# A change to a kernel

A Trainium2 kernel in raw Bass. Each change is traced through the code before it is run; then its result is given, and at the end why.

## The inputs

From the reference program:

~~~python
D_MODEL = 1024
BATCH = 1
SEQ = 512
DEPTH = 2
N_MIXERS = 2
GDN_HEADS = 8
GDN_DK = 128
GDN_DV = 128
GDN_CONV = 4
GDN_CHUNK = 64
GDN_IN = 2 * GDN_HEADS * GDN_DK + 2 * GDN_HEADS * GDN_DV + 2 * GDN_HEADS
DSA_HEADS = 16
DSA_QK_DIM = 64
DSA_V_DIM = 64
DSA_Q_LORA = 256
DSA_KV_LORA = 256
IDX_HEADS = 8
IDX_DIM = 64
TOPK_MAX = 256
Q_BLOCK = 128
DSA_IN = DSA_Q_LORA + DSA_KV_LORA + IDX_DIM + IDX_HEADS
FFN_HIDDEN = -(-8 * D_MODEL // (3 * 256)) * 256
NORM_EPS = 1e-6
L2_EPS = 1e-6
kernel_name = "hybrid_gdn_dsa_sandwich_adaln_trunk"
~~~

The reference program's inputs, by name, type and shape:

~~~text
x: float32 [1, 512, 1024]
c: float32 [1, 1024]
ada_w: float32 [2, 1024, 6144]
ada_b: float32 [2, 6144]
norm_g: float32 [2, 4, 1024]
ffn_w_in: float32 [2, 1024, 5632]
ffn_w_out: float32 [2, 2816, 1024]
gdn_w_in: float32 [1, 1024, 4112]
gdn_conv_w: float32 [1, 4, 3072]
gdn_a_log: float32 [1, 8]
gdn_dt_bias: float32 [1, 8]
gdn_norm_g: float32 [1, 128]
gdn_w_out: float32 [1, 1024, 1024]
dsa_w_in: float32 [1, 1024, 584]
dsa_q_norm_g: float32 [1, 256]
dsa_kv_norm_g: float32 [1, 256]
dsa_w_uq: float32 [1, 256, 1024]
dsa_w_uk: float32 [1, 16, 64, 256]
dsa_w_uv: float32 [1, 16, 256, 64]
dsa_w_qidx: float32 [1, 256, 512]
dsa_kidx_ln_g: float32 [1, 64]
dsa_kidx_ln_b: float32 [1, 64]
dsa_w_out: float32 [1, 1024, 1024]
~~~

## The kernel

This version passes the check below. Parts that the changes do not touch are left out, as marked.

~~~python
from contextlib import ExitStack
import concourse.bass as bass
from concourse import mybir
F32 = mybir.dt.float32
F32R = mybir.dt.float32r
ALU = mybir.AluOpType
ACT = mybir.ActivationFunctionType
AX_X = mybir.AxisListType.X
P = 128
BIG = 1.0e30
TAKEN = -3.0e38
EPS = 1e-6
class Chain:
    def __init__(self, eng, sem):
        self.eng, self.sem, self.n, self.turns = eng, sem, 0, None
# ... lines 16 to 43 left out
def over_heads(square, n=4):
    return square.unsqueeze(1).to_broadcast([P, n, square.shape[-1]])
def along(cols, m=P):
    return cols.unsqueeze(2).to_broadcast([P, cols.shape[-1], m])
def build_trunk(nc, x, c, ada_w, ada_b, norm_g, ffn_w_in, ffn_w_out,
# ... lines 49 to 51 left out
    _, S, D = x.shape
    DC = D // P
    NB = S // P
# ... lines 55 to 76 left out
    with ExitStack() as ctx:
        place = [(nc.sbuf_base + 31) // 32 * 32]
        def fixed(name, shape, dt=F32, at=None):
            size = 4
            for n in shape[1:]:
                size *= n
            size = (size + 31) // 32 * 32
            if at is None:
                at = place[0]
                place[0] += size
                assert place[0] <= nc.sbuf_usable_end, name
            t = nc.alloc_sbuf_tensor_at(name, shape, dt, offset=at)
            return t
# ... lines 90 to 100 left out
        ident = fixed("ident", [P, P])
# ... lines 102 to 105 left out
        half = fixed("half", [P, 64])
        VEC = DC + 8 * DC + 1 + 2 * LC
        vec_t = fixed("vec_t", [P, VEC])
# ... lines 109 to 112 left out
        mod = fixed("mod", [P, 96])
        c_act = fixed("c_act", [P, DC])
        coef = fixed("coef", [P, 2, 4, DC])
# ... lines 116 to 119 left out
        x_t = fixed("x_t", [P, NB, D])
        eu = fixed("eu", [P, NB * H, P], at=x_at)
        small_at = place[0]
        diag = fixed("diag", [P, NB, P])
        tmp = fixed("tmp", [P, 3, S])
        var = fixed("var", [P, 32])
        rinv = fixed("rinv", [P, 32])
        row_var = fixed("row_var", [P, 2, NB])
        row_rinv = fixed("row_rinv", [P, 2, NB])
        row_stat = fixed("row_stat", [P, 2, NB, 2])
        ada_acc = fixed("ada_acc", [P, 512])
        h_base = place[0]
        h_hi = fixed("h_hi", [P, DC, S], F32R)
        h_lo = fixed("h_lo", [P, DC, S], F32R)
        ada_base = place[0]
        ada_in = [fixed(f"ada_in{i}", [P, 4, 512]) for i in range(2)]
        phase = place[0]
        pre = Region(phase)
        row_vec = pre("row_vec", [VEC, P])
        row_bias = pre("row_bias", [96, P])
        row_conv = pre("row_conv", [96, P])
        early_slab = {j: [pre(f"early_slab{j}{i}", [P, 4, 512]) for i in range(2)] for j in (2, 3)}
# ... lines 142 to 147 stand in the diff
        z_t = fixed("z_t", [P, H, S], at=ada_base)
        xq = fixed("xq", [P, NB * H, 64], at=qkv_at + 8192)
        lt_at = gdn.at
# ... lines 151 to 235 left out
        ps = ctx.enter_context(nc.psum_tensor("ps", [P, 8, S], F32))
        sems = {}
        def sem(name):
            if name not in sems:
                sems[name] = ctx.enter_context(nc.semaphore(name))
            return sems[name]
        raw_in = [sem(f"raw_in{i}") for i in range(2)]
        vec_in, x_in = sem("vec_in"), sem("x_in")
        hi_done, lo_done, tile_done = sem("hi_done"), sem("lo_done"), sem("tile_done")
# ... lines 245 to 251 left out
        def f32(t):
            return t.bitcast(F32)
# ... lines 254 to 257 left out
        def shift(layer, k, d):
            at = layer * 48 + k * DC + d
            return mod[:, at:at + 1]
        SQ_BASE = [0, 2]
        def load_quad(sp, q, src_a, src_b, kc=8):
# ... lines 263 to 289 left out
        def act_split(act, q, s, kc=8, src=None, dst=None, free=None):
            act.wait_ge(raw_in[s // 2], q * 16 + 16)
            if free is not None:
                act.wait_ge(*free)
            elif not (isinstance(q, int) and q == 0):
                act.wait_ge(tile_done, q * 4 + s - 3)
            nc.scalar.activation(split_tile(w_hi, s, kc) if dst is None else dst(w_hi),
                                 raw_tile(s, kc) if src is None else src, ACT.Copy).then_inc(hi_done, 1)
        def split(eng, ops, q, s, kc=8, src=None, dst=None):
            eng.wait_ge(hi_done, q * 4 + s + 1)
            lo, hi = (split_tile(w, s, kc) if dst is None else dst(w) for w in (w_lo, w_hi))
            ops.tensor_tensor(lo, raw_tile(s, kc) if src is None else src, f32(hi),
                              ALU.subtract).then_inc(lo_done, 1)
        def dve_split(dve, q, s, kc=8, src=None, dst=None):
            split(dve, nc.vector, q, s, kc, src, dst)
        def pe_tile(pe, q, s, r_hi, r_lo, kc=8, before=None, ready=None, to=None):
            pe.wait_ge(lo_done, q * 4 + s + 1)
# ... lines 307 to 317 left out
        def pe_first_tokens(pe, q):
            part = slice(0, 2 * P)
            for s in range(2):
                pe.wait_ge(hi_done, q * 4 + s + 1)
                hi = split_tile(w_hi, s)
                for k in range(DC):
                    nc.tensor.matmul(ps[:, s, part], hi[:, k, :], h_hi[:, k, part], start=k == 0, stop=False,
                                     skip_group_check=True)
                    nc.tensor.matmul(ps[:, s, part], hi[:, k, :], h_lo[:, k, part], start=False, stop=False,
                                     skip_group_check=True)
        def pe_last_tokens(pe, q, m):
            part, h = slice(2 * P, 4 * P), OUT_H[m]
            for s in range(2):
                pe.wait_ge(lo_done, q * 4 + s + 1)
                hi, lo = split_tile(w_hi, s), split_tile(w_lo, s)
                for k in range(DC):
                    if s == 0:
                        pe.wait_ge(sem("h_rounded"), 8 * h + 7 + (k >= 4))
                    nc.tensor.matmul(ps[:, s, part], hi[:, k, :], h_hi[:, k, part], start=False, stop=False,
                                     skip_group_check=True)
                    if k < DC - 1:
                        nc.tensor.matmul(ps[:, s, :], lo[:, k, :], h_hi[:, k, :], start=False, stop=False,
                                         skip_group_check=True)
            for s in range(2):
                hi, lo = split_tile(w_hi, s), split_tile(w_lo, s)
                for k in range(DC):
                    if s == 0:
                        pe.wait_ge(sem("h_made"), 8 * h + 7 + (k >= 4))
                    nc.tensor.matmul(ps[:, s, part], hi[:, k, :], h_lo[:, k, part], start=False, stop=False,
                                     skip_group_check=True)
                nc.tensor.matmul(ps[:, s, :], lo[:, DC - 1, :], h_hi[:, DC - 1, :], start=False, stop=True,
# ... lines 349 to 355 stand in the diff
            def product(s, k):
                hi, lo = split_tile(w_hi, s)[:, k, :], split_tile(w_lo, s)[:, k, :]
                nc.tensor.matmul(ps[:, s, :], hi, r_hi[:, k, :], start=k == 0, stop=False)
                nc.tensor.matmul(ps[:, s, :], hi, r_lo[:, k, :], start=False, stop=False)
                return nc.tensor.matmul(ps[:, s, :], lo, r_hi[:, k, :], start=False, stop=k == DC - 1)
# ... lines 361 to 366 stand in the diff
            if middle:
                middle()
            for s in range(4):
# ... lines 370 to 373 left out
                last.then_inc(tile_done, 1)
                if after:
                    after(s)
# ... lines 377 to 383 stand in the diff
                if isinstance(j, int) and j < 4:
                    dve.wait_ge(slab_here(j)[b], (16, 32, 32, 32)[j])
                else:
                    dve.wait_ge(ada_late[b], j * 16 - 48)
            for k in (quarter % 2 * 2, quarter % 2 * 2 + 1):
                cc = c_act[:, 4 * b + k:4 * b + k + 1]
                if b == 0 and k == 0:
                    ins = nc.vector.tensor_scalar(ada_sum(j)[:, :], slab_place(j)[b][:, k, :], cc, None, ALU.mult)
                else:
                    ins = nc.vector.scalar_tensor_tensor(ada_sum(j)[:, :], slab_place(j)[b][:, k, :], cc,
                                                         ada_sum(j)[:, :], ALU.mult, ALU.add)
                if k == 3:
                    ins.then_inc(ada_used, 1)
                    dve.wait_ge(ada_used, ada_turn(j) * 2 + b + 1)
                else:
                    ch(ins)
        def dve_ada_beside(dve, ch, j, s, first=None):
            if s == 1 and not (isinstance(j, int) and j == first):
                dve_ada_out(dve, ch, j - 1)
            for quarter in ((), (0,), (1,), (2, 3))[s]:
# ... lines 404 to 417 stand in the diff
            for k in ks:
                m = layer * 48 + (1, 2, 4, 5)[k] * DC
                g0 = DC + (layer * 4 + k) * DC
                ch(nc.vector.scalar_tensor_tensor(coef[:, layer, k, d0:d1], mod[:, m + d0:m + d1], 1.0,
                                                  vec_t[:, g0 + d0:g0 + d1], ALU.add, ALU.mult))
# ... lines 423 to 435 left out
        def dve_var(dve, n, width=D):
            dve.wait_ge(sem("stat_made"), n + 1)
            nc.vector.tensor_scalar(var[:, 0:NB], ps[:, 4, 0:NB * P:P], 1.0 / width, EPS,
                                    ALU.mult, ALU.add).then_inc(sem("row_made"), 1)
            dve.wait_ge(sem("row_root"), 1 + 16 + n + 1)
            nc.vector.tensor_tensor(diag[:, :, :], over_heads(ident[:, :]), along(rinv[:, 0:NB]),
                                    ALU.mult).then_inc(sem("x_diag"), 1)
        def pool_root(pool, n):
            pool.wait_ge(sem("row_made"), 1 + 16 + n + 1)
            nc.gpsimd.tensor_tensor(rinv[:, 0:NB], var[:, 0:NB], half[:, 0:NB], ALU.pow)\
                .then_inc(sem("row_root"), 1)
        def pe_bcast(pe, n):
            pe.wait_ge(sem("x_diag"), diag_no(1, NB - 1) + n + 1)
# ... lines 449 to 502 stand in the diff
        OUT_H = [2, 3, 5]
        OUT_NORM = [(0, 2), (1, 0), (1, 2)]
        OUT_K = [DC, PARTS[2], DC, PARTS[2]]
        def load_out(sp, q, w, kc):
            w = rows(w)
            for q_at, k0 in ((q, 0), (q + 1, 4)):
                n = min(4, kc - k0) // 2
                if n == 1:
                    for side in range(2):
                        sp.wait_ge(lo_done, q_at * 4 - 2 + side)
# ... lines 513 to 540 left out
        def dve_cdiag(dve, m, tile, layer):
            nc.vector.tensor_tensor(tile, over_heads(ident[:, :], DC), along(coef[:, layer, 1 + 2 * (m % 2), :]),
                                    ALU.mult).then_inc(sem("x_diag"), 1)
        def pe_cb(pe, m, bank0):
            src = CDIAG[m].rearrange("p (a b) n -> p a (b n)", a=2)
            pe.wait_ge(sem("x_diag"), 2 if m == 0 else diag_no(m - 1, NB - 1) + 1 if m == 1 else diag_no(m - 1, -1))
            for j in range(2):
                last = nc.tensor.matmul(ps[:, bank0 + j, :], ones[:, :], src[:, j, :], start=True, stop=True)
            last.then_inc(sem("h_mm"), 1)
        def act_cb(act, m, bank0):
            act.wait_ge(sem("h_mm"), DC + 1 if m == 0 else turn_no(m - 1, 3, 1) + 1)
# ... lines 552 to 565 left out
        def pe_turn_x(pe, m, b):
            pe.wait_ge(sem("x_diag"), diag_no(m, b))
            if b >= 2:
                pe.wait_ge(sem("h_made"), 8 * OUT_H[m] + 2 * (b - 2) + 2)
            for g in range(2):
# ... lines 571 to 576 left out
                last.then_inc(sem("h_mm"), 1)
        def pe_out(pe, m, q, kc, s_hi, s_lo, ready=None, free=None):
            late = LATE[m]
            for b in range(NB):
                if b >= 2 and m % 2:
                    pe.wait_ge(sem("y_added"), 8 * (m // 2) + 2 * (b - 2) + 2)
                elif b >= 2:
                    pe.wait_ge(sem("row_sq"), sq_no(m, b - 2, 0) + 2)
# ... lines 585 to 587 left out
                def product(k, j):
                    hi, lo = (w_hi[:, k, :], w_lo[:, k, :]) if k < 4 else (late[0][:, k - 4, :], late[1][:, k - 4, :])
                    cols, toks, to = slice(j * S, (j + 1) * S), slice(b * P, (b + 1) * P), 2 * (b % 2) + j
# ... lines 591 to 593 left out
                for k in range(4):
                    if b == 0:
                        pe.wait_ge(lo_done, 4 * q + k + 1)
# ... lines 597 to 604 left out
                for j in range(2):
                    for k in range(4, kc):
                        if b == 0:
                            per = 4 // (kc - 4)
                            pe.wait_ge(lo_done, 4 * q + 4 + (k - 4) * per + (per if per == 1 else j + 1))
# ... lines 610 to 622 left out
        def act_out(act, m, nxt):
            layer, k = OUT_NORM[m] if m < 3 else (0, 0)
            def affine(dst, b, d):
                return nc.scalar.activation(dst[:, d, b * P:(b + 1) * P], ps[:, 4 + 2 * (b % 2), d * P:(d + 1) * P],
                                            ACT.Identity, scale=coef[:, layer, k, d:d + 1],
                                            bias=shift(layer, 3 * (k // 2), d))
            def high(b, g):
                toks, part = slice(b * P, (b + 1) * P), slice(4 * g, 4 * g + 4)
                nc.scalar.activation(h_hi[:, part, toks], h_raw[:, part, toks], ACT.Copy)\
                    .then_inc(sem("h_rounded"), 1)
            def h_first(b):
                act.wait_ge(sem("h_mm"), turn_no(m, b, 0))
                for d in range(4):
                    affine(h_raw, b, d).then_inc(sem("h_affine"), 1)
# ... lines 637 to 643 stand in the diff
                for d in range(4):
                    last = affine(h_hi, b, d)
                last.then_inc(sem("h_rounded"), 1)
                h_second(b)
            for b in range(NB):
                for j in range(2):
# ... lines 650 to 653 left out
                    act.wait_ge(sem("row_sq"), sq_no(m, b, 0) + j)
                    nc.scalar.activation(tmp[:, 2, :], y_half(m, b, j), ACT.Square, scale=D ** -0.5,
                                         accum_out=row_stat[:, 0, b, j:j + 1]).then_inc(sem("row_sq"), 1)
# ... lines 657 to 662 left out
                for j in range(2):
                    act.wait_ge(sem("x_made"), 2 * (NB * m + b) + j + 1)
                    act.wait_ge(sem("row_sq"), sq_no(m, b, 1) + j)
                    nc.scalar.activation(tmp[:, 2, :], x_t[:, b, j * S:(j + 1) * S], ACT.Square, scale=D ** -0.5,
                                         accum_out=row_stat[:, 1, b, j:j + 1]).then_inc(sem("row_sq"), 1)
# ... lines 668 to 678 left out
        def dve_out(dve, m, nxt):
            layer, k = OUT_NORM[m] if m < 3 else (0, 0)
            def scaled(b, meanwhile=None):
                if m % 2:
                    for j in range(2):
                        dve.wait_ge(sem("y_mm"), Y_MM[m] + 2 * b + j + 1)
                        nc.vector.tensor_tensor(y_half(m, b, j), y_half(m, b, j), ps[:, 2 * (b % 2) + j, :],
                                                ALU.add).then_inc(sem("y_added"), 1)
                if b == 0:
                    dve.wait_ge(sem("cb_out"), 2 * m + 2)
                for j in range(2):
                    if m % 2:
                        dve.wait_ge(sem("y_added"), 8 * (m // 2) + 2 * b + j + 1)
                    else:
                        dve.wait_ge(sem("row_sq"), sq_no(m, b, 0) + j + 1)
                    if b:
                        dve.wait_ge(sem("x_made"), 2 * (NB * m + b - 1) + j + 1)
                    nc.vector.tensor_tensor(tmp[:, j, :], y_half(m, b, j), CB[m][:, j * S:(j + 1) * S], ALU.mult)\
                        .then_inc(sem("y_scaled"), 1)
                dve.wait_ge(sem("row_sq"), sq_no(m, b, 0) + 2)
                nc.vector.scalar_tensor_tensor(row_var[:, 0, b:b + 1], row_stat[:, 0, b, 0:1], EPS,
                                               row_stat[:, 0, b, 1:2], ALU.add, ALU.add).then_inc(sem("row_made"), 1)
                if meanwhile:
# ... lines 702 to 708 stand in the diff
                    nc.vector.scalar_tensor_tensor(x_half, tmp[:, j, :], row_rinv[:, 0, b:b + 1], x_half,
                                                   ALU.mult, ALU.add).then_inc(sem("x_made"), 1)
            def root(b):
                dve.wait_ge(sem("row_sq"), sq_no(m, b, 1) + 2)
                nc.vector.scalar_tensor_tensor(row_var[:, 1, b:b + 1], row_stat[:, 1, b, 0:1], EPS,
                                               row_stat[:, 1, b, 1:2], ALU.add, ALU.add).then_inc(sem("row_made"), 1)
                dve.wait_ge(sem("row_root"), row(m, b, 1) + 2)
                nc.vector.tensor_scalar(diag[:, b, :], ident[:, :], row_rinv[:, 1, b:b + 1], None, ALU.mult)\
                    .then_inc(sem("x_diag"), 1)
            def h_scale(b, g):
                dve.wait_ge(sem("h_mm"), turn_no(m, b, g))
                for d in range(4):
                    nc.vector.tensor_scalar(h_raw[:, 4 * g + d, b * P:(b + 1) * P],
                                            ps[:, 4 + 2 * (b % 2) + g, d * P:(d + 1) * P],
                                            coef[:, layer, k, 4 * g + d:4 * g + d + 1],
                                            shift(layer, 3 * (k // 2), 4 * g + d),
                                            ALU.mult, ALU.add).then_inc(sem("h_scaled"), 1)
            def h_low(b, g):
# ... lines 727 to 733 stand in the diff
            for b in range(end):
                scaled(b)
                if m == 3:
# ... lines 737 to 750 left out
            dve.wait_ge(sem("h_rounded"), 8 * OUT_H[m] + 2 * end + 1)
# ... lines 752 to 759 left out
        def pool_out(pool, m):
            for b in range(NB):
                pool.wait_ge(sem("row_made"), row(m, b, 0) + 2)
                nc.gpsimd.tensor_tensor(row_rinv[:, 0, b:b + 1], row_var[:, 0, b:b + 1], half[:, 0:1], ALU.pow)\
                    .then_inc(sem("row_root"), 1)
                if m == 3:
                    continue
                pool.wait_ge(sem("row_made"), row(m, b, 1) + 2)
                nc.gpsimd.tensor_tensor(row_rinv[:, 1, b:b + 1], row_var[:, 1, b:b + 1], half[:, 0:1], ALU.pow)\
                    .then_inc(sem("row_root"), 1)
        def h_here(eng, m, d):
            eng.wait_ge(sem("h_made"), 8 * m + d + 1)
# ... lines 772 to 814 left out
        def dve_conv(dve, ch, n):
            dve.wait_ge(sem("gdn_out_of_ps"), n + 1)
            for j in range(CONV - 1):
                ins = nc.vector.scalar_tensor_tensor(conv_a[n % 2], conv_u[n % 2][:, j:j + S],
# ... lines 819 to 909 left out
        def act_abs(act, m):
# ... lines 911 to 913 left out
            for h in range(HG):
                nc.scalar.activation(unit(eu, m)[:, h, :], heads_of(2 + m % 2)[:, h, :], ACT.Abs, scale=-1.0,
                                     bias=column(gsum[:, 0, :, :], m, h)).then_inc(sem("abs_made"), 1)
# ... lines 917 to 977 left out
        def act_va(act, m):
            act.wait_ge(sem("nb_made"), 1)
            act.wait_ge(sem("v_turned"), m + 1)
            for h in range(HG):
                nc.scalar.activation(chunk(2 * H, m)[:, h, :], heads_of(2 + m % 2)[:, h, :], ACT.Copy,
                                     scale=column(a_f, m, h)).then_inc(sem("va_made"), 1)
# ... lines 984 to 1189 left out
        def gdn_slot_pe(pe, n):
# ... lines 1191 to 1198 left out
            if n in (3, 6, 8, 11, 14, 16):
                pe_ada(pe, {3: 4, 6: 5, 8: 6, 11: 7, 14: 8, 16: 9}[n])
# ... lines 1201 to 1216 left out
                pe_half_z(pe)
            if n >= 26:
                pe_sum_of(pe, n - 18)
# ... lines 1220 to 1225 stand in the diff
            pe_first_quad(pe, 0, h_hi, h_lo, lambda k: h_here(pe, 0, k), after=lambda s: gdn_slot_pe(pe, s),
                          middle=lambda: late_shift(pe))
            for n in range(4, N_TILES):
                free = n - 3 if n < 6 else n - 1
                pe_tile(pe, n // 4, n % 4, h_hi, h_lo, before=lambda: pe.wait_ge(sem("gdn_out_of_ps"), free),
                        to=n % 2)
                gdn_slot_pe(pe, n)
            pe_sum_of(pe, 14)
# ... lines 1234 to 1252 left out
        def kg_out(act, m):
# ... lines 1254 to 1256 left out
            for h in range(HG):
                nc.scalar.activation(kg_ring[m % 2][:, h, :], heads_of(0)[:, h, :], ACT.Identity,
                                     scale=column(gexp[:, 2, :, :], m, h)).then_inc(sem("kg_made"), 1)
        def u_out(act, m):
            act.wait_ge(sem("u_mm"), m + 1)
            nc.scalar.activation(u_ring[m % 2], heads_of(5), ACT.Copy).then_inc(sem("u_made"), 1)
        def from_state(act, m):
            act.wait_ge(sem("f1_mm"), m - 1)
            for h in range(HG):
                nc.scalar.activation(chunk(0, m)[:, h, :], heads_of(3)[:, h, :], ACT.Identity,
                                     scale=column(gexp[:, 0, :, :], m, h)).then_inc(sem("t_made"), 1)
# ... lines 1268 to 1270 left out
        def o_rounded(act, m):
            act.wait_ge(sem("gated"), m + 1)
            nc.scalar.activation(unit_h(h_hi, m), unit_z(m), ACT.Copy).then_inc(sem("h_rounded"), 1)
# ... lines 1274 to 1290 left out
        def r_of(dve, m):
            dve.wait_ge(sem("ks_mm"), m - 1)
            for h in range(HG):
                nc.vector.scalar_tensor_tensor(r_ring[m % 2][:, h, :], heads_of(4)[:, h, :], column(nc_f, m, h),
                                               chunk(2 * H, m)[:, h, :], ALU.mult, ALU.add).then_inc(sem("r_made"), 1)
        def attn_of(dve, m):
            dve.wait_ge(sem("kq_mm"), m + 1)
            dve.wait_ge(sem("eu_made"), m + 1)
            tt(unit(eu, m), heads_of(2), unit(eu, m), ALU.mult).then_inc(sem("attn_made"), 1)
# ... lines 1300 to 1353 left out
            pool.wait_ge(sem("h_rounded"), DC + m + 1)
            nc.gpsimd.tensor_tensor(unit_h(h_lo, m), unit_z(m), f32(unit_h(h_hi, m)), ALU.subtract)\
                .then_inc(sem("h_made"), 1)
# ... lines 1357 to 1370 left out
            pool.wait_ge(sem("h_made"), DC + UNITS)
# ... lines 1372 to 1454 left out
            pe.wait_ge(sem("h_made"), DC + 2 * b + 1 + (k >= 4))
# ... lines 1456 to 1463 left out
        def dve_y(dve, layer, p, q, b, j, yt, add):
# ... lines 1465 to 1468 left out
            half = y_ffn[:, b, j * S:(j + 1) * S]
# ... lines 1470 to 1477 left out
        def ffn_sp(sp, layer):
            w_in, w_out = rows(ffn_w_in[layer]), ffn_w_out[layer]
            for p in range(3):
# ... lines 1481 to 1491 left out
                for j in range(2):
                    dst = [flat(raw[side][:, :, :]).rearrange("p (k n) -> p k n", n=S) for side in range(2)]
                    cols = slice(j * S, (j + 1) * S)
# ... lines 1495 to 1589 left out
        def ffn_pe(pe, layer, m):
            for p in range(3):
# ... lines 1592 to 1622 left out
                for j in range(2):
                    for b in range(NB):
# ... lines 1625 to 1629 left out
                        for k in range(PARTS[p]):
                            if b == 0 and k % 2 == 0:
                                pe.wait_ge(lo_done, 4 * (q + n + j) + k // 2 + 1)
# ... lines 1633 to 1643 left out
                        if layer == 0 and b == 0:
                            pe_ada(pe, 13 + 6 * p + j)
                if layer == 0 and p == 0:
                    pe_cb(pe, 1, 4)
        def dsa_views(quad, s):
            if quad == 1 and s == 0:
# ... lines 1650 to 1652 left out
        def dsa_sp(sp):
            w_in = rows(dsa_w_in[0])
            sp.wait_ge(lo_done, Q_DSA * 4)
# ... lines 1656 to 1659 left out
            load_quad(sp, Q_DSA + 1,
                      [(small, w_in[:, :, 2 * LAT:], raw_in[0]), (qi, rows(dsa_w_qidx[0]), x_in)],
# ... lines 1662 to 1665 left out
            load_quad(sp, Q_DSA + 2, [(uk, dsa_w_uk[0].rearrange("(g a) d n -> (a d) g n", a=2), raw_in[0])],
                      [(uv[:, 0, :, :], uv_src[:, 0, :, :], raw_in[1]),
                       (uv[:, 1, :, :], uv_src[:, 1, :, :], x_in)])
            load_out(sp, Q_DSA_OUT, dsa_w_out[0], DC)
# ... lines 1670 to 1678 stand in the diff
            dve_split(dve, Q_DSA + quad, s, src=src, dst=dst)
        def dsa_split_pool(pool, quad, s):
            src, dst = dsa_views(quad, s)
            split(pool, nc.gpsimd, Q_DSA + quad, s, src=src, dst=dst)
# ... lines 1683 to 1693 left out
        def dsa_in_pe(pe, m):
            for s in range(4):
                if s == 0:
                    pe_last_tokens(pe, Q_DSA, 1)
                elif s >= 2:
                    pe_tile(pe, Q_DSA, s, h_hi, h_lo)
                if s == 2:
                    pe_stats(pe, 0, sq_lat[:, 0, :, :], LC)
            pe.wait_ge(lo_done, 4 * Q_DSA + 5)
# ... lines 1703 to 1714 left out
            pe.wait_ge(lo_done, 4 * Q_DSA + 6)
# ... lines 1716 to 1730 left out
        def logits_pe(pe, b):
# ... lines 1732 to 1735 left out
            for j in range(IH):
                t = (b - 1) * IH + j
                if t == 2:
                    pe.wait_ge(sem("row_made"), 19)
# ... lines 1740 to 1754 left out
        def dsa_q_pe(pe):
            for j in range(8):
# ... lines 1757 to 1767 left out
                cols = slice(j * P, (j + 1) * P)
# ... lines 1769 to 1791 left out
        def dsa_keys_pe(pe):
            for j in range(8):
# ... lines 1794 to 1798 left out
                for k in range(LC):
                    cols = slice(j * P, (j + 1) * P)
# ... lines 1801 to 1803 left out
        def dsa_v_pe(pe):
            for j in range(8):
                b, cols = j // 2, slice(j % 2 * 512, j % 2 * 512 + 512)
# ... lines 1807 to 1963 left out
        def att_exps(act, u):
# ... lines 1965 to 1968 left out
            for a in range(2):
                act.wait_ge(sem("nmax_made"), 2 * u + a + 1)
                part = s_m[:, u % 2, a, 0:n]
                nc.scalar.activation(part, part, ACT.Exp, bias=nmax[:, 2 * (u % 2) + a:2 * (u % 2) + a + 1],
                                     scale=-1.0, accum_out=psum_p[:, i % 2, 2 * b + a:2 * b + a + 1])\
# ... lines 1974 to 2021 left out
        def att_act(act, nxt):
            for t in range(NU + 8):
# ... lines 2024 to 2029 left out
                if t >= 7 and t % NB == 3 and t // NB - 1 < AH // 2:
                    i = t // NB - 1
                    act.wait_ge(sem("o_mm"), NB * i + NB)
                    nc.scalar.activation(o_sb[:, i % 2, :], ps[:, 6 + i % 2, :], ACT.Copy).then_inc(sem("o_out"), 1)
                if t >= 8 and t % NB == 0 and t // NB - 2 < AH // 2:
# ... lines 2035 to 2038 left out
                    nc.scalar.activation(rsum_t[0:40, :], ps[0:40, 6 + i % 2, 0:P], ACT.Copy).then_inc(sem("rt_out"), 1)
                if t >= 10 and t % NB == 2:
                    o_hi(act, t // NB - 2)
        def o_hi(act, i):
            act.wait_ge(sem("att_scaled"), i + 1)
            nc.scalar.activation(o_t_hi[:, i, :], o_sb[:, i % 2, :], ACT.Copy).then_inc(sem("h_rounded"), 1)
        def turned_out(eng, u, a):
# ... lines 2046 to 2049 left out
            if a == 0:
                ins = nc.scalar.activation(p_t[:, u % 2, a, 0:n], ps[:, 4 + a, 0:n], ACT.Copy)
            else:
                ins = nc.vector.tensor_copy(p_t[:, u % 2, a, 0:n], ps[:, 4 + a, 0:n])
            ins.then_inc(sem(f"pt_out{a}"), 1)
        def att_dve(dve, ch):
            def masked(u):
# ... lines 2057 to 2059 left out
                for a in range(2):
# ... lines 2061 to 2063 left out
                    nc.vector.tensor_tensor_reduce(s_m[:, u % 2, a, 0:n], ps[:, at, 0:n], mask[:, b, 0:n], -1.0, -TAKEN,
                                                   ALU.add, ALU.min, nmax[:, at:at + 1]).then_inc(sem("nmax_made"), 1)
            for t in range(NU + 8):
# ... lines 2067 to 2070 left out
                if t >= 5 and t % NB == 1 and t // NB - 1 < AH // 2:
# ... lines 2072 to 2078 left out
                    nc.vector.tensor_tensor(r_parts[:, i % 2, 32:40], rsum[:, i % 2, :], high, ALU.subtract)\
                        .then_inc(sem("rsum_made"), 1)
                if t >= 9 and t % NB == 1 and t // NB - 2 < AH // 2:
# ... lines 2082 to 2084 left out
                    nc.vector.tensor_tensor(o_sb[:, i % 2, :], o_sb[:, i % 2, :], ps[:, 6 + i % 2, :], ALU.mult)\
# ... lines 2086 to 2088 left out
        def o_lo(dve, i):
            dve.wait_ge(sem("h_rounded"), 32 + i + 1)
            nc.vector.tensor_tensor(o_t_lo[:, i, :], o_sb[:, i % 2, :], f32(o_t_hi[:, i, :]), ALU.subtract)\
                .then_inc(sem("h_made"), 1)
# ... lines 2093 to 2095 left out
        def _(sp):
# ... lines 2097 to 2099 left out
            sp.dma_start(row_conv[:, :], gdn_conv_w[0].rearrange("j (k p) -> (j k) p", p=P)).then_inc(vec_in, 16)
            sp.dma_start(row_vec[9 * DC:9 * DC + 1, :], gdn_norm_g).then_inc(vec_in, 16)
            sp.dma_start(row_vec[9 * DC + 1:9 * DC + 1 + LC, :], dsa_q_norm_g[0].rearrange("(k p) -> k p", p=P))\
                .then_inc(vec_in, 16)
# ... lines 2104 to 2111 stand in the diff
                load_quad(sp, i, w_in[:, :, bass.ds(at, 256)], w_in[:, :, bass.ds(at + 256, 256)])
            gdn_quad(0)
            for jj in (1, 3):
                load_ada(sp, 0, jj)
# ... lines 2116 to 2127 left out
            sp.dma_start(x_t[:, :, :], x[0].rearrange("(b p) d -> p b d", p=P)).then_inc(x_in, 16)
# ... lines 2129 to 2131 left out
            for b in range(NB):
                for j in range(2):
                    sp.wait_ge(sem("x_made"), 2 * (3 * NB + b) + j + 1)
                    sp.dma_start(out[0, b * P:(b + 1) * P, j * S:(j + 1) * S], x_t[:, b, j * S:(j + 1) * S])\
# ... lines 2136 to 2138 left out
        def _(pool):
# ... lines 2140 to 2147 left out
            nc.gpsimd.memset(half[:, :], -0.5).then_inc(sem("consts"), 1)
# ... lines 2149 to 2164 left out
            nc.gpsimd.tensor_tensor(mean[:, :], mean[:, :], half[:, 0:NB], ALU.pow).then_inc(sem("small_root"), 1)
# ... lines 2166 to 2183 left out
        def _(act):
            act.wait_ge(sem("vec_out"), 1)
            nc.scalar.activation(c_act[:, :], vec_t[:, 0:DC], ACT.Silu).then_inc(sem("c_made"), 1)
            act_first(act)
            act.wait_ge(sem("misc_in"), 16 * N_MISC)
            nc.scalar.activation(ba_hi[:, :, :], ba_raw[:, :, :], ACT.Copy).then_inc(sem("ba_rounded"), 1)
# ... lines 2190 to 2202 left out
        def _(dve):
            ch = Chain(dve, sem("dve_chain"))
            dve.wait_ge(sem("vec_turned"), 1)
            nc.vector.tensor_copy(vec_t[:, :], ps[:, 6, 0:VEC]).then_inc(sem("vec_out"), 1)
            dve.wait_ge(sem("vec_out"), 1)
            ch.inc(nc.vector.tensor_copy(bias_t[:, :], ps[:, 6, 128:224]))
            ch(nc.vector.tensor_copy(conv_t[:, :, :], ps[:, 6, 256:352].rearrange("p (j k) -> p j k", j=CONV)))
# ... lines 2210 to 2224 stand in the diff
                dve_ada(dve, ch, 3, part)
            dve.wait_ge(ada_mm, 4)
            nc.vector.tensor_tensor(mod[:, 4:8], ps[:, 7, 0:4], bias_t[:, 4:8], ALU.add).then_inc(sem("shift_out"), 1)
# ... lines 2228 to 2234 stand in the diff
            for n in range(N_TILES):
                gdn_slot_dve(dve, ch, n)
            states_dve(dve, ch)
            dve_out(dve, 0, lambda s: dve_split(dve, Q_FFN[0], s))
            ffn_dve(dve, ch, 0)
            dve_out(dve, 1, lambda s: dve_split(dve, Q_DSA, s))
# ... lines 2241 to 2252 left out
            dve.wait_ge(lo_done, 4 * Q_DSA + 12)
            att_dve(dve, ch)
            dve.wait_ge(lo_done, 4 * Q_DSA_OUT + 4)
# ... lines 2256 to 2258 left out
            dve_out(dve, 2, lambda s: dve_split(dve, Q_FFN[1], s))
# ... lines 2260 to 2303 left out
~~~

## The check

Each version is built for the chip and then run in the instruction-level simulator with its race detector on. The run must end, and the outputs must be finite and agree with the reference within bounds. A version can fail by a data race, a semaphore race, a deadlock, NaN or inf, wrong values, a read of memory that it has not written, or a refusal by the build. The simulator fills memory that was never written with NaN and refuses most reads of bytes that still belong to an earlier tile.

## Change 1, to the kernel above

~~~diff
--- before.py
+++ after.py
@@ -142,6 +142,7 @@
         assert pre.at <= phase + 65536
         junk = fixed("junk", [P, NB, D], at=h_base)
         h_raw = fixed("h_raw", [P, DC, S], at=h_base + 16384)
+        x_norm = fixed("x_norm", [P, NB, D], at=phase + 49152)
         gdn = Region(phase)
         qkv_at = gdn.at
         qkv = gdn("qkv", [P, QKV, S])
@@ -349,7 +350,6 @@
                                  skip_group_check=True).then_inc(tile_done, 1)
         def pe_first_quad(pe, q, r_hi, r_lo, ready, before=None, after=None, between=None, middle=None):
             side = 4
-            pe.wait_ge(lo_done, q * 4 + 4)
             for s in range(4):
                 if before:
                     before(s)
@@ -361,6 +361,8 @@
             for k in range(side):
                 ready(k)
                 for s in range(4):
+                    if k == 0:
+                        pe.wait_ge(lo_done, q * 4 + s + 1)
                     product(s, k)
                 if between:
                     between(k)
@@ -377,7 +379,7 @@
         def ada_turn(j):
             return (0, 2, 1, 3)[j] if isinstance(j, int) and j < 4 else j
         def ada_sum(j):
-            return tmp[:, 0, :] if isinstance(j, int) and j == 3 else ada_acc
+            return tmp[:, 0, :] if isinstance(j, int) and j in (2, 3) else ada_acc
         def dve_ada(dve, ch, j, quarter):
             b = quarter // 2
             if quarter % 2 == 0:
@@ -404,14 +406,14 @@
                 dve_ada(dve, ch, j, quarter)
         def pe_ada(pe, j):
             pe.wait_ge(ada_used, ada_turn(j) * 2 + 2)
-            at = 4 if isinstance(j, int) and j == 3 else 0
+            at = 4 if isinstance(j, int) and j in (2, 3) else 0
             for n in range(4):
                 last = nc.tensor.matmul(ps[:, 7, at + n:at + n + 1], ada_sum(j)[:, n * P:(n + 1) * P], ones[:, 0:1],
                                         start=True, stop=True)
             last.then_inc(ada_mm, 1)
         def dve_ada_out(dve, ch, j):
             dve.wait_ge(ada_mm, ada_turn(j) + 1)
-            at = 4 if isinstance(j, int) and j == 3 else 0
+            at = 4 if isinstance(j, int) and j in (2, 3) else 0
             ch(nc.vector.tensor_tensor(mod[:, bass.ds(j * 4, 4)], ps[:, 7, at:at + 4],
                                        bias_t[:, bass.ds(j * 4, 4)], ALU.add))
         def dve_coef(dve, ch, layer, ks, d0=0, d1=DC):
@@ -449,54 +451,72 @@
             nc.tensor.matmul(ps[:, ROOT_BANK[n], :], ones[:, :], flat(diag[:, :, :]), start=True, stop=True)\
                 .then_inc(sem("root_out"), 1)
         def act_first(act):
-            act.wait_ge(x_in, 16)
             for b in range(NB):
+                act.wait_ge(sem("x_first"), 16 * b + 16)
                 nc.scalar.activation(junk[:, b, :], x_t[:, b, :], ACT.Square, scale=D ** -0.5,
                                      accum_out=row_stat[:, 0, b, 0:1]).then_inc(sem("row_sq"), 1)
-            for d in range(DC):
+            act.wait_ge(sem("coef_made"), 1)
+            for d in range(4):
                 act.wait_ge(sem("h_mm"), d + 1)
-                nc.scalar.activation(h_raw[:, d, :], ps[:, d % 4, :], ACT.Copy).then_inc(sem("h_affine"), 1)
-                if d % 2:
-                    act_split(act, 0, d // 2)
-            for d in range(DC):
-                act.wait_ge(sem("h_scaled"), d + 1)
+                nc.scalar.activation(h_raw[:, d, :], ps[:, d, :], ACT.Identity, scale=coef[:, 0, 0, d:d + 1],
+                                     bias=shift(0, 0, d)).then_inc(sem("h_affine"), 1)
+                act.wait_ge(sem("h_affine"), d + 1)
                 nc.scalar.activation(h_hi[:, d, :], h_raw[:, d, :], ACT.Copy).then_inc(sem("h_rounded"), 1)
-        def dve_first_root(dve):
-            dve.wait_ge(sem("row_sq"), NB)
-            nc.vector.tensor_scalar(row_var[:, 0, :], row_stat[:, 0, :, 0], EPS, None, ALU.add)\
-                .then_inc(sem("row_made"), 1)
-            dve.wait_ge(sem("row_root"), 1)
-            nc.vector.tensor_tensor(diag[:, :, :], over_heads(ident[:, :]), along(row_rinv[:, 0, :]),
-                                    ALU.mult).then_inc(sem("x_diag"), 1)
+                if d == 1:
+                    for s in range(4):
+                        act_split(act, 0, s)
+            for d in range(4, DC):
+                act.wait_ge(sem("h_mm"), d + 1)
+                nc.scalar.activation(h_raw[:, d, :], ps[:, d, :], ACT.Copy).then_inc(sem("h_affine"), 1)
+            for d in range(4, DC):
+                act.wait_ge(sem("h_scaled"), d - 3)
+                nc.scalar.activation(h_hi[:, d, :], h_raw[:, d, :], ACT.Copy).then_inc(sem("h_rounded"), 1)
+        def dve_first_norm(dve):
+            for b in range(NB):
+                last = b == NB - 1
+                dve.wait_ge(sem("row_sq"), b + 1)
+                nc.vector.tensor_scalar(row_var[:, 0, b:b + 1], row_stat[:, 0, b, 0:1], EPS, None, ALU.add)\
+                    .then_inc(sem("row_made" if last else "first_var"), 1)
+                dve.wait_ge(*((sem("row_root"), 1) if last else (sem("first_root"), b + 1)))
+                for cols in ((slice(0, S), slice(S, D)) if last else (slice(0, D),)):
+                    ins = nc.vector.tensor_scalar(x_norm[:, b, cols], x_t[:, b, cols], row_rinv[:, 0, b:b + 1], None,
+                                                  ALU.mult)
+                    ins.then_inc(sem("x_diag" if last and cols.start else "first_x"), 1)
         def pool_first_root(pool):
-            pool.wait_ge(sem("row_made"), 1)
-            nc.gpsimd.tensor_tensor(row_rinv[:, 0, :], row_var[:, 0, :], half[:, 0:NB], ALU.pow)\
-                .then_inc(sem("row_root"), 1)
+            for b in range(NB):
+                last = b == NB - 1
+                pool.wait_ge(*((sem("row_made"), 1) if last else (sem("first_var"), b + 1)))
+                nc.gpsimd.tensor_tensor(row_rinv[:, 0, b:b + 1], row_var[:, 0, b:b + 1], half[:, 0:1], ALU.pow)\
+                    .then_inc(sem("row_root" if last else "first_root"), 1)
         def pe_first_turn(pe):
+            pe_ada(pe, 2)
+            for b in range(NB):
+                pe.wait_ge(sem("first_x"), b + 1)
+                for d in range(4):
+                    last = nc.tensor.transpose(ps[:, d, b * P:(b + 1) * P], x_norm[:, b, d * P:(d + 1) * P],
+                                               ident[:, :])
+                    if b == NB - 1:
+                        last.then_inc(sem("h_mm"), 1)
             pe.wait_ge(sem("x_diag"), 1)
-            for d in range(DC):
-                if d == 6:
-                    pe_ada(pe, 2)
-                if d >= 4:
-                    pe.wait_ge(sem("h_affine"), d - 3)
+            pe.wait_ge(sem("coef_made"), 1)
+            for d in range(4, DC):
                 for b in range(NB):
-                    last = nc.tensor.matmul(ps[:, d % 4, b * P:(b + 1) * P], x_t[:, b, d * P:(d + 1) * P],
-                                            diag[:, b, :], start=True, stop=True)
+                    last = nc.tensor.transpose(ps[:, d, b * P:(b + 1) * P], x_norm[:, b, d * P:(d + 1) * P],
+                                               ident[:, :])
                 last.then_inc(sem("h_mm"), 1)
-        def dve_first_h(dve, d0):
-            def low(d):
-                dve.wait_ge(sem("h_rounded"), d + 1)
-                nc.vector.tensor_tensor(h_lo[:, d, :], h_raw[:, d, :], f32(h_hi[:, d, :]), ALU.subtract)\
-                    .then_inc(sem("h_made"), 1)
-            for d in range(d0, d0 + 4):
+        def dve_h_low(dve, d):
+            dve.wait_ge(sem("h_rounded"), d + 1)
+            nc.vector.tensor_tensor(h_lo[:, d, :], h_raw[:, d, :], f32(h_hi[:, d, :]), ALU.subtract)\
+                .then_inc(sem("h_made"), 1)
+        def dve_second_h(dve):
+            for d in range(4, DC):
                 dve.wait_ge(sem("h_affine"), d + 1)
                 nc.vector.tensor_scalar(h_raw[:, d, :], h_raw[:, d, :], coef[:, 0, 0, d:d + 1],
                                         shift(0, 0, d), ALU.mult, ALU.add).then_inc(sem("h_scaled"), 1)
-                if d > d0:
-                    low(d - 1)
-            low(d0 + 3)
-            if d0:
-                h_here(dve, 0, DC - 1)
+                if d > 4:
+                    dve_h_low(dve, d - 1)
+            dve_h_low(dve, DC - 1)
+            h_here(dve, 0, DC - 1)
         def raw_half(s):
             return flat(raw[s // 2][:, :, :])[:, (s % 2) * 1024:(s % 2 + 1) * 1024]
         OUT_Q = [Q_GDN_OUT, Q_FFN[0] + N_FFN - 2, Q_DSA_OUT, Q_FFN[1] + N_FFN - 2]
@@ -637,7 +657,7 @@
                 act.wait_ge(sem("h_affine"), DC + 12 * m + 4 * b + 4)
                 high(b, 0)
             def h_second(b):
-                act.wait_ge(sem("h_scaled"), DC + 20 * m + 4 * b + 4)
+                act.wait_ge(sem("h_scaled"), 4 + 20 * m + 4 * b + 4)
                 high(b, 1)
             def h_last(b):
                 act.wait_ge(sem("h_mm"), turn_no(m, b, 0))
@@ -702,7 +722,7 @@
                     meanwhile()
                 dve.wait_ge(sem("row_root"), row(m, b, 0) + 2)
                 if m == 0 and b == 0:
-                    dve.wait_ge(x_in, 32)
+                    dve.wait_ge(x_in, 16)
                 for j in range(2):
                     dve.wait_ge(sem("y_scaled"), 8 * m + 2 * b + j + 1)
                     x_half = x_t[:, b, j * S:(j + 1) * S]
@@ -727,7 +747,7 @@
                 toks, part = slice(b * P, (b + 1) * P), slice(4 * g, 4 * g + 4)
                 dve.wait_ge(sem("h_rounded"), 8 * OUT_H[m] + 2 * b + g + 1)
                 if b == NB - 1:
-                    dve.wait_ge(sem("h_scaled"), DC + 20 * m + 12 + (8 if g == 0 else 4))
+                    dve.wait_ge(sem("h_scaled"), 4 + 20 * m + 12 + (8 if g == 0 else 4))
                 nc.vector.tensor_tensor(h_lo[:, part, toks], h_raw[:, part, toks], f32(h_hi[:, part, toks]),
                                         ALU.subtract).then_inc(sem("h_made"), 1)
             end = NB - 1
@@ -1220,6 +1240,7 @@
             if n == 30:
                 pe_cb(pe, 0, 6)
         def late_shift(pe):
+            pe.wait_ge(sem("h_affine"), DC)
             pe_ada(pe, 1)
             pe_ada(pe, 3)
         def gdn_in_pe(pe):
@@ -1670,9 +1691,9 @@
         def dsa_split_act(act, quad, s):
             src, dst = dsa_views(quad, s)
             if (quad, s) == (1, 1):
+                act.wait_ge(x_in, 32)
+            if (quad, s) == (2, 3):
                 act.wait_ge(x_in, 48)
-            if (quad, s) == (2, 3):
-                act.wait_ge(x_in, 64)
             act_split(act, Q_DSA + quad, s, src=src, dst=dst)
         def dsa_split_dve(dve, quad, s):
             src, dst = dsa_views(quad, s)
@@ -2104,8 +2125,9 @@
             sp.dma_start(row_vec[9 * DC + 1 + LC:VEC, :], dsa_kv_norm_g[0].rearrange("(k p) -> k p", p=P))\
                 .then_inc(vec_in, 16)
             load_ada(sp, 0, 0)
-            sp.dma_start(x_t[:, :, :], x[0].rearrange("(b p) d -> p b d", p=P)).then_inc(x_in, 16)
             load_ada(sp, 0, 2)
+            for b in range(NB):
+                sp.dma_start(x_t[:, b, :], x[0, b * P:(b + 1) * P, :]).then_inc(sem("x_first"), 16)
             w_in = rows(gdn_w_in[0])
             def gdn_quad(i):
                 at = COLS[i]
@@ -2210,15 +2232,22 @@
             dve.wait_ge(sem("c_made"), 1)
             for part in range(4):
                 dve_ada(dve, ch, 0, part)
-            dve_first_root(dve)
-            dve_ada_out(dve, ch, 0)
             for part in range(4):
                 dve_ada(dve, ch, 2, part)
-            for s in range(4):
-                dve_split(dve, 0, s)
+            dve_ada_out(dve, ch, 0)
             dve_ada_out(dve, ch, 2)
-            dve_coef(dve, ch, 0, [0], 0, 4)
-            dve_first_h(dve, 0)
+            dve_coef(dve, ch, 0, [0], 0, 3)
+            nc.vector.scalar_tensor_tensor(coef[:, 0, 0, 3:4], mod[:, DC + 3:DC + 4], 1.0, vec_t[:, DC + 3:DC + 4],
+                                           ALU.add, ALU.mult).then_inc(sem("coef_made"), 1)
+            dve_first_norm(dve)
+            dve_split(dve, 0, 0)
+            dve_h_low(dve, 0)
+            dve_split(dve, 0, 1)
+            dve_h_low(dve, 1)
+            dve_split(dve, 0, 2)
+            dve_split(dve, 0, 3)
+            dve_h_low(dve, 2)
+            dve_h_low(dve, 3)
             for part in range(4):
                 dve_ada(dve, ch, 1, part)
             for part in range(4):
@@ -2228,7 +2257,7 @@
             dve_ada_out(dve, ch, 3)
             dve_coef(dve, ch, 0, [0], 4, 8)
             dve.wait_ge(sem("shift_out"), 1)
-            dve_first_h(dve, 4)
+            dve_second_h(dve)
             dve.wait_ge(sem("ba_rounded"), 1)
             nc.vector.tensor_tensor(ba_lo[:, :, :], ba_raw[:, :, :], f32(ba_hi[:, :, :]), ALU.subtract)\
                 .then_inc(sem("ba_split"), 1)
~~~

### Trace

1. The hunks, in order.
- `x_norm` [P,4,1024] is placed at phase+49152.
- `pe_first_quad` drops its wait on `lo_done` 4 and waits s+1 per tile at k=0.
- `ada_sum` moves j=2 to `tmp[:,0,:]` and to columns 4:8 of bank 7.
- `act_first` is rewritten: `x_first`, `coef_made`, banks 0..7, `h_affine`, `h_rounded`, and the splits after d=1.
- Root and norm go per block, with `first_var`, `first_root`, `first_x`.
- `pe_first_turn` transposes `x_norm` into banks 0..7.
- `dve_first_h` becomes `dve_h_low` and `dve_second_h`.
- `h_scaled` bases go from 8 to 4, and `x_in` thresholds drop by 16.
- `late_shift` waits on `h_affine` 8.
- sp loads x in four DMAs, and the DVE program is reordered.

2. Space for `x_norm`. It covers phase+49152 to phase+65536. The `pre` tiles take three 512-byte rows and four slabs of 8192, 34304 bytes in all, so they stay below it. The gdn tiles over these bytes are in left-out lines. The one printed bound is the assertion at 65536, which the new tile meets exactly. Nothing printed overlaps it while it is live.

3. `ada_sum` for j=2. Does j=3 overwrite `tmp[:,0,:]` while PE reads j=2? DVE runs `dve_ada_out(2)`, a wait for `ada_mm` 2, before any j=3 quarter. The turns 0,2,1,3 match DVE order and PE order 2, 1, 3. In bank 7, j=0 fills 0:4 and j=2 fills 4:8; both are read before `coef_made`. This closes the question about `tmp[:,0,:]`.

4. Banks 4..7. PE waits for `coef_made` before its transposes at d=4..7. DVE issues that increment after both ada reads and after the bank 6 copies, which go through `vec_out` and the chain. ACT then copies banks 4..7, raising `h_affine` to 8, and `late_shift` waits for 8 before `pe_ada(1)` rewrites bank 7. For these accesses the upper banks are guarded.

5. Counts. `h_mm`: the b=3 transposes give 1..4, then d=4..7 give 5..8, total 8 as before. `h_affine` is 8, `h_rounded` 8, `h_made` 8. `h_scaled` now ends at 4, and its later bases use 4. `x_diag` gets 1, `row_made` 1, `row_root` 1. `x_in` loses one 16, and its printed waits drop by 16. The totals agree.

6. Aliases. `junk` lies on `h_hi` and `h_raw` on `h_lo`. The first `h_hi` write follows `h_mm` 1, which follows `first_x` 4, which follows `row_sq` 4, so the junk writes are finished. `h_lo` from `h_raw` is an in-place elementwise subtract over the same d. The shares hold.

7. The x loads. Four DMAs add 16 each to `x_first`, with no wait between them; ACT waits for 16, 32, 48, 64. Can 16 be met by parts of several DMAs? The Trainium skill's DMA page states that completion is not FIFO per issuing engine and that two DMAs in flight on one semaphore can fill each other's count. So `x_first` >= 16 does not prove that block 0 has landed. This is a real hazard on the chip; whether the check models one issuing queue as ordered is not shown. It stays open as a semaphore fault.

8. Lower banks in the first quad. PE's transposes put d=0..3 in banks 0..3. ACT reads bank d in `nc.scalar.activation(h_raw[:, d, :], ps[:, d, :], ACT.Identity, ...)`. The ACT order is: read bank 0, round, read bank 1, round, `act_split` s=0..3 (`hi_done` 1..4), read bank 2, round, read bank 3, round.

9. PE's overwrite. `product(s, 0)` writes `ps[:, s, :]` with start=True. `ready(0)` is `h_made` 1, and then each s waits for `lo_done` s+1.
- s=0: `h_made` 1 needs `h_rounded` 1, hence `h_affine` 1. Bank 0 has been read.
- s=1: `lo_done` 2 needs `hi_done` 2, which ACT issues after its wait for `h_affine` 2. Bank 1 has been read.
- s=2: `lo_done` 3 comes from DVE's third split. The DVE sequence is split 0, low 0, split 1, low 1, split 2. It needs `hi_done` 3 and `h_rounded` 2. Both increments precede the ACT read of bank 2.
- s=3: `lo_done` 4 needs `hi_done` 4, which is also issued before ACT reads banks 2 and 3. DVE places `dve_h_low(2)` and `dve_h_low(3)` after split 3, so their waits give no edge.

10. Is another edge present? `before` is not given for this call. The `h_affine` 8 wait sits in `middle`, after all products for k=0..3. `ready(1)` waits for `h_made` 2, which needs only `h_rounded` 2, and it runs after k=0 has written all four banks anyway. `pe_first_turn` has no wait on `h_affine` any more; its waits are `ada_used` (in `pe_ada(2)`), `first_x`, `x_diag` and `coef_made`, and none of them needs these ACT reads. The old form copied all eight slices before the first `h_rounded`, so `h_made` 1 covered the banks; the new interleaving loses that cover. PE's writes to banks 2 and 3 are unordered with ACT's reads of the same banks and quadrants. The PSUM page calls for a guard by bank × quadrant and describes a collision error and wrong reads.

11. Rough timing. ACT would usually reach bank 2 after four splits of 1024 elements, while DVE needs three splits and two lows before `lo_done` 3. The read often comes first, so values may survive, but no semaphore carries that order.

12. Remaining places. No wait cycle appears: the ACT splits need only `raw_in`, DVE splits need `hi_done`, and PE needs DVE. The fp32 transposes write fp32 PSUM from SBUF, which is legal. Each [P,1] `pow` on Pool reads SBUF.

13. Weighing. The missing edge on banks 2 and 3 exists in every schedule and is a plain unordered write against a read. The shared `x_first` count comes earlier in the program, but its detection depends on how DMA completion is modelled. The forecast is a data race on the PSUM banks, with a semaphore race as the next candidate.

Verdict before the run: it fails with a data race (chance of passing: 12 in 100).

### Result

The version failed with a semaphore race.

~~~text
SemaphoreRace: Activation (I-770) waits for semaphore $115 x_first >= 16, which can be met by SP (I-176) (incremented it to 16) and also by SP (I-179) (incremented it to 64): on hardware the wait may pass after either.
~~~

## Why change 1 failed

Another version passed the same check. Against the failing version (the hunks that bear on the fault; 3 others are left out):

~~~diff
--- before.py
+++ after.py
@@ -452,13 +452,13 @@
                 .then_inc(sem("root_out"), 1)
         def act_first(act):
             for b in range(NB):
-                act.wait_ge(sem("x_first"), 16 * b + 16)
+                act.wait_ge(sem(f"x_first{b}"), 16)
                 nc.scalar.activation(junk[:, b, :], x_t[:, b, :], ACT.Square, scale=D ** -0.5,
                                      accum_out=row_stat[:, 0, b, 0:1]).then_inc(sem("row_sq"), 1)
             act.wait_ge(sem("coef_made"), 1)
             for d in range(4):
                 act.wait_ge(sem("h_mm"), d + 1)
-                nc.scalar.activation(h_raw[:, d, :], ps[:, d, :], ACT.Identity, scale=coef[:, 0, 0, d:d + 1],
+                nc.scalar.activation(h_raw[:, d, :], ps[:, 4 + d, :], ACT.Identity, scale=coef[:, 0, 0, d:d + 1],
                                      bias=shift(0, 0, d)).then_inc(sem("h_affine"), 1)
                 act.wait_ge(sem("h_affine"), d + 1)
                 nc.scalar.activation(h_hi[:, d, :], h_raw[:, d, :], ACT.Copy).then_inc(sem("h_rounded"), 1)
@@ -2127,7 +2132,7 @@
             load_ada(sp, 0, 0)
             load_ada(sp, 0, 2)
             for b in range(NB):
-                sp.dma_start(x_t[:, b, :], x[0, b * P:(b + 1) * P, :]).then_inc(sem("x_first"), 16)
+                sp.dma_start(x_t[:, b, :], x[0, b * P:(b + 1) * P, :]).then_inc(sem(f"x_first{b}"), 16)
             w_in = rows(gdn_w_in[0])
             def gdn_quad(i):
                 at = COLS[i]
~~~

The failing version loads `x_t` with four DMAs on SP, each ending in `.then_inc(sem("x_first"), 16)`, with no wait between them. Activation waits with `act.wait_ge(sem("x_first"), 16 * b + 16)`, so for thresholds 16, 32, 48 and 64.

Each DMA's 16 is a sum of separate increments, and four DMAs can be in flight together. A value of 16 can therefore be made of partial increments from several blocks. The message states this for threshold 16: it can be met by I-176, which brought the count to 16, and by I-179, which brought it to 64. These are likely the loads of block 0 and block 3. Only the wait for 64 needs every increment.

The repair gives each load its own semaphore, `sem(f"x_first{b}")`, and each wait becomes 16 on that semaphore. Only one DMA feeds each count, so this cures the fault.

The deciding rule comes from both the message and the Trainium skill's DMA page. That page says completion is not FIFO per issuing engine and that in-flight DMAs sharing a semaphore can pass an early wait; it reports stale partitions observed on trn2. A chip could therefore square an `x_t` block that has not fully landed.

The trace in hindsight. Step 7 found the cause and cited the right rule, then left it open on "whether the check models one issuing queue as ordered is not shown". The check lists semaphore races. The four loads without a wait and the rising thresholds already broke the skill page's rule of one semaphore per in-flight slot. Step 13 ranked this below the PSUM finding, though step 13 itself placed it earlier in the program.

Step 2 is wrong in one point: the printed assertion tests `pre.at`, not `x_norm`. A tile given `at=` skips the space assertion in `fixed`.

Steps 8 to 10 still hold on recount. `product(2, 0)` needs only `lo_done` 3, and nothing orders it after Activation's read of `ps[:, 2, :]`. That race is not run and not named by the message. The passing version does not have it: Activation reads `ps[:, 4 + d, :]` there, while the products write banks 0 to 3.

To carry over. When one load is split into several DMAs that share a semaphore, check every wait below the final total: unless waits separate the DMAs, partial increments of later ones can satisfy it.
